# A change to a kernel

A Trainium2 kernel in raw Bass. Each change is traced through the code before it is run; then its result is given, and at the end why.

## The inputs

From the reference program:

~~~python
D_MODEL = 1024
BATCH = 1
SEQ = 256
DEPTH = 2
D_MIX = D_MODEL
HG_HEADS = 4
HG_DK = 128
HG_DV = 128
HG_W = HG_HEADS * HG_DV
HG_CHUNK = 64
NSA_HEADS = 8
NSA_KV_HEADS = 2
NSA_DH = 64
NSA_G = NSA_HEADS // NSA_KV_HEADS
NSA_W = NSA_HEADS * NSA_DH
KV_W = NSA_KV_HEADS * NSA_DH
CMP_BLOCK = 32
CMP_STRIDE = 16
CMP_HIDDEN = 128
SLC_BLOCK = 64
SLC_TOPK = 16
SLC_Q_BLOCK = 64
WINDOW = 512
Q_BLOCK = 128
FORCE_SCORE = 1e4
ROPE_THETA = 500000.0
ROPE_DIM = NSA_DH // 4
PLE_DIM = 256
RMS_EPS = 1e-6
IN_SPLITS = (HG_W,) * 5 + (NSA_W,) + (KV_W,) * 6 + (3 * NSA_HEADS, NSA_W)
IN_COLS = 5 * HG_W + NSA_W + 6 * KV_W + 3 * NSA_HEADS + NSA_W
N_EVEN = (DEPTH + 1) // 2
N_ODD = DEPTH // 2
LRU_WIDTH = D_MODEL // 2
LRU_HEADS = 8
LRU_HEAD_DIM = LRU_WIDTH // LRU_HEADS
LRU_CONV = 4
LRU_C = 8.0
LRU_MIN_RAD = 0.9
LRU_MAX_RAD = 0.999
SC_WIDTH = D_MODEL // 2
SC_CONV = 3
EVEN_IN = 2 * LRU_WIDTH + 3 * SC_WIDTH
SGU_WIDTH = D_MODEL // 2
SGU_HEADS = 8
CHUNK = 128
FOX_HEADS = 8
def setup_inputs(seed=0):
    out = dict(first_inputs(seed))
    for name, value in second_inputs(seed + 1).items():
        if name != "x":
            out[name + "_2"] = value
    return out
def setup_inputs(seed=0):
    import zlib
    import numpy as np
    out = dict(_drawn_inputs(seed))
    spreads = {}
    factors = {'hgrn_onorm_g': 4.602,
     'nsa_qnorm_g': 8.0,
     'nsa_knorm_g': 8.0,
     'cmp_pe': 4.902,
     'ple_norm_g': 5.378,
     'lru_ba_2': 8.0,
     'lru_bx_2': 5.257,
     'sgu_norm_2': 5.59,
     'fox_bf_2': 4.945,
     'sgu_b_2': 2.892}
    for name, (base, spread) in spreads.items():
        noise = np.random.default_rng([zlib.crc32(name.encode()), seed]).standard_normal(out[name].shape)
        drawn = base * np.exp(spread * noise) if base else spread * noise
        out[name] = __import__('jax').numpy.asarray(drawn.astype(out[name].dtype))
    for name, factor in factors.items():
        out[name] = (out[name] * factor).astype(out[name].dtype)
    return out
~~~

## The kernel

This version passes the check below. Parts that the changes do not touch are left out, as marked.

~~~python
from contextlib import ExitStack
import numpy as np
import concourse.bass as bass
from concourse import mybir
P = 128
T = 256
NT = T // P
D = 1024
ND = D // P
DEPTH = 2
HALF = 512
NH4 = HALF // P
IN1 = 4376
PLE = 256
FF = 2816
NFF = FF // P
# ... lines 17 to 21 left out
SLOTS = 3
PANEL = 2048
# ... lines 24 to 37 left out
def const_table():
    p = np.arange(P)
    parts = [("ident", np.eye(P)), ("ones", np.ones((P, P))),
# ... lines 41 to 73 left out
NCONST = max(a + n for a, n in CONST_COLS.values())
# ... lines 75 to 83 left out
NVEC = _n
NVT = (NVEC + P - 1) // P
# ... lines 86 to 106 left out
NKH = ND // 2
# ... lines 108 to 117 left out
    def put(key, src, c0, n, split=True):
# ... lines 119 to 134 left out
LOADS, LOAD_NO, SPLIT_NO = panel_plan()
# ... lines 136 to 139 left out
SPLIT_KEYS = list(SPLIT_NO)
def build(nc, a, out):
    fills = {}
    bank_fills = [0] * 8
    with ExitStack() as ctx:
# ... lines 145 to 147 left out
        def sem(name):
            if name not in sems:
                sems[name] = ctx.enter_context(nc.semaphore(name))
            return sems[name]
        PS = ctx.enter_context(nc.psum_tensor("ps", [P, 4096], F32))
        ps = [PS[:, 512 * b:512 * (b + 1)] for b in range(8)]
        psum_full = [sem(f"psum_full{b}") for b in range(8)]
        psum_free = [sem(f"psum_free{b}") for b in range(8)]
        panel_landed = [sem(f"panel_landed{s}") for s in range(SLOTS)]
        high_ready, low_ready = sem("panel_high_ready"), sem("panel_low_ready")
        panel_free = {}
        order_of = {}
        high_from = {}
        split_from = {}
        def v3(t, n, off=0):
            w = t.shape[1] - off
            return t[:, off:off + w].rearrange("p (n w) -> p n w", n=n)
        H = sb("residual", ND * T)
        XH, XL = sb("input_high", ND * T, F32R), sb("input_low", ND * T, F32R)
        SQ = sb("squares", ND * T)
        RAW = sb("panels", SLOTS * PANEL)
        HI, LO = sb("panels_high", SLOTS * PANEL, F32R), sb("panels_low", SLOTS * PANEL, F32R)
        Y = UW = XF = SQ
        RINV = sb("rinv", T)
        CN = sb("consts", NCONST)
        LM = sb("level_masks", NBLK_LVL * BLK, I32)
        AB = sb("decay_blocks", 8 * BLK)
        VC = sb("vectors", NVT * P)
        IDB = sb("ident_bf16", P, BF16)
        NGB = sb("causal_neg_bf16", P, BF16)
# ... lines 178 to 180 left out
        SPC = sb("lru_rate", 40)
        W2 = sb("cmp_w2", 256)
        FK = sb("forget_key", 2048)
# ... lines 184 to 190 left out
        QN = sb("q_nope", 1024)
        QP = sb("query", 1024)
        U = nc.alloc_sbuf_tensor_at("unscaled", [P, 4096], F32R, offset=unscaled_at)
        assert nc.sbuf_base == unscaled_at + 4 * 4096
        QR = sb("q_rope", 1024)
        AC = sb("decay_cross", 512)
        VT = sb("values_nsa", 512)
        GT = sb("nsa_gates", 48)
# ... lines 199 to 206 stand in the diff
        VCB = sb("cmp_values", 512)
        HID = sb("cmp_hidden", 64)
        HIDV = sb("cmp_hidden_rep", P)
        KC = sb("cmp_k", 64)
# ... lines 211 to 217 left out
        raw, high_slots, low_slots = ([t[:, s * PANEL:(s + 1) * PANEL] for s in range(SLOTS)] for t in (RAW, HI, LO))
        def const(name):
            at, n = CONST_COLS[name]
            return CN[:, at:at + n]
        def vec(name, n=0, m=1):
            at = VEC_AT[name] + n
            return VC[:, at:at + m]
        h3, xf3, sq3, xh3, xl3 = (v3(t, ND) for t in (H, XF, SQ, XH, XL))
        ident = const("ident")
# ... lines 227 to 244 left out
        xt = FK[:, :].rearrange("p (n d) -> p n d", n=NT)
# ... lines 246 to 248 left out
        vrows = v3(QN, 8)
# ... lines 250 to 252 left out
        def full(eng, name):
            b, k = fills[name]
            eng.wait_ge(psum_full[b], k + 1)
        def free(name):
            return psum_free[fills[name][0]]
        def drained(eng, name):
            b, k = fills[name]
            eng.wait_ge(psum_free[b], k + 1)
        def bank(name):
            return ps[fills[name][0]]
        agenda = {l: [] for l in range(2 * DEPTH)}
        normed_last = {}
        vec_dmas = []
        for name, rows in VEC_ROWS:
# ... lines 267 to 271 left out
            while done_rows < rows:
                at = VEC_AT[name] + done_rows
                n = min(rows - done_rows, P - at % P)
                for c0 in ((0, 64) if wide64 else (0,)):
# ... lines 276 to 285 stand in the diff
        sq_ready, sq_folded = sem("squares_ready"), sem("squares_folded")
        rinv_ready = sem("rinv_ready")
        xf_ready, xh_ready = sem("normed_f32_ready"), sem("normed_high_ready")
        xn_ready = sem("normed_ready")
# ... lines 290 to 324 left out
        gains = {2 * l: ("norm_g", 8 * l) for l in range(DEPTH)}
        gains.update({2 * DEPTH: ("mix0_norm_2", 0), 2 * DEPTH + 1: ("ffn_norm_2", 0),
                      2 * DEPTH + 2: ("mix1_norm_2", 0), 2 * DEPTH + 3: ("ffn_norm_2", 8)})
        unscaled_no = {n: i for i, n in enumerate(gains)}
        uh_ready, u_ready = sem("unscaled_high_ready"), sem("unscaled_ready")
        forget_gate_ready = sem("hg_forget_sigmoid_ready")
        lru_conv_ready = sem("lru_conv_ready")
        first_taps_done, gate_taps_ready = sem("ffn_first_taps_done"), sem("ffn_last_gate_taps_ready")
# ... lines 333 to 338 stand in the diff
        @block.tensor
        def _(pe):
            last_done = [None]
            def begin(name, b):
                k = bank_fills[b]
                bank_fills[b] += 1
                fills[name] = (b, k)
                if k > 0:
                    pe.wait_ge(psum_free[b], k)
                return ps[b]
            def done(name, ins):
                order_of[name] = len(order_of)
                ins.then_inc(psum_full[fills[name][0]], 1)
                last_done[0] = name
            next_split = [SLOTS]
            def release(key):
                b, k = fills[last_done[0]]
                freed(key, (psum_full[b], k + 1), order_of[last_done[0]])
# ... lines 357 to 368 left out
            def landed(key):
                n = LOAD_NO[key]
                pe.wait_ge(panel_landed[n % SLOTS], LANDED[n])
            def split(key):
                pe.wait_ge(low_ready, SPLIT_NO[key] + 1)
            def raw_panel(key, nk=ND, n=512):
                return raw[LOAD_NO[key] % SLOTS][:, 0:nk * n].rearrange("p (k n) -> p k n", k=nk)
            def parts(key, nk=ND, n=256):
                s = SPLIT_NO[key] % SLOTS
                return [t[s][:, 0:nk * n].rearrange("p (k n) -> p k n", k=nk) for t in (high_slots, low_slots)]
            def product3(dst, w, x, start, stop, **kw):
                pe.matmul(dst, w[1], x[0], start=start, stop=False if not kw else True, **kw)
                pe.matmul(dst, w[0], x[1], start=False, stop=False if not kw else True, **kw)
                return pe.matmul(dst, w[0], x[0], start=False, stop=stop, **kw)
            def chunk(dst, w, col, mixed=None, normed=None):
                for k in range(ND):
                    if mixed is not None:
                        pe.wait_ge(y_ready, 4 * mixed + k // 2 + 1)
                    if normed is not None:
                        pe.wait_ge(xn_ready, 8 * normed + k + 1)
# ... lines 389 to 402 left out
            def two_chunks(name, b, key, mixed=None, normed=None):
                begin(name, b)
                split(key)
                for j in range(2):
                    ins = chunk(ps[b][:, j * T:(j + 1) * T], parts(key), j * P, mixed if j == 0 else None,
                                normed if j == 0 else None)
                done(name, ins)
                release(key)
            def first_two(names, b, keys, nidx, sum_bank=0, sum_at=None):
                x = [(uh[k], ul[k]) if nidx in gains else (xh3[:, k, :], xl3[:, k, :]) for k in range(ND)]
                for i in range(2):
                    if names:
                        begin(names[i], b[i])
                    split(keys[i])
                    for k in range(ND):
                        if sum_at == (i, k):
                            folded_sum(nidx, sum_bank)
                        if i == 0 and nidx in gains:
                            pe.wait_ge(u_ready, 8 * unscaled_no[nidx] + k + 1)
                        elif i == 0:
                            pe.wait_ge(xn_ready, 8 * nidx + k + 1)
                        for j in range(2):
                            ins = product3(ps[b[i]][:, j * T:(j + 1) * T],
                                           [t[:, k, j * P:(j + 1) * P] for t in parts(keys[i])],
                                           x[k], k == 0 and j == 0, True, skip_group_check=True)
                    if names:
                        done(names[i], ins)
                        release(keys[i])
                    else:
                        ins.then_inc(psum_full[b[i]], 1)
# ... lines 433 to 449 left out
            def norm_sum(nidx, b=0, quarters=range(4)):
                for g in quarters:
                    if g == 0:
                        begin(f"ms{nidx}", b)
                    pe.wait_ge(sq_ready, 4 * nidx + g + 1)
                    for c in (2 * g, 2 * g + 1):
                        ins = pe.matmul(ps[b][:, 0:T], ones, sq3[:, c, :], start=(c == 0), stop=(c == ND - 1))
                    if g == 3:
# ... lines 458 to 478 stand in the diff
                    begin(f"{tag}S{r}_{u}", b[r])
                for n in range(NT):
                    w, c = (n + 1) * P, n * P
                    for r in range(2):
# ... lines 483 to 510 left out
            def values(tag, u, pidx, vals, o, start, close=None):
# ... lines 512 to 514 left out
                for r in range(2):
                    pe.matmul(o[64 * r:64 * r + 64, :], vals(0, r), pt_lo[bb][:, r, :],
                              start=start, stop=True, skip_group_check=True)
                    ins = pe.matmul(o[64 * r:64 * r + 64, P:T], vals(1, r), pt_hi[bb][:, r, :],
                                    start=False, stop=True, skip_group_check=True)
                if close:
                    done(close, ins)
# ... lines 522 to 546 stand in the diff
                    for m in range(DEPTH):
                        begin(f"p{m}", 1 + m)
                        for k in range(2):
                            for n in range(NT):
                                ins = pe.transpose(ps[1 + m][:, k * T + n * P:k * T + (n + 1) * P],
                                                   ptok[:, m * NT + n, k * P:(k + 1) * P], ident)
                        done(f"p{m}", ins)
                def level(n, g):
                    if n == 0:
                        pe.wait_ge(hg_ready, l + 1)
                        drained(pe, f"hq{g}_{l}")
# ... lines 558 to 758 left out
                def output_rows(g, ks):
# ... lines 760 to 763 left out
                    for j in range(2):
                        for k in ks:
                            pe.wait_ge(y_ready, 4 * l + k // 2 + 1)
                            ins = product3(ps[b][:, j * T:(j + 1) * T], [t[:, k, j * P:(j + 1) * P] for t in parts(key)],
                                           (xh3[:, k, :], xl3[:, k, :]), k == 0 and j == 0, True,
                                           skip_group_check=True)
# ... lines 770 to 818 left out
            for l in range(DEPTH):
                L = DEPTH + l
                todo = noting(L)
                if l == 0:
                    def panels(*names):
                        for name, b in names:
                            for g in range(2):
                                two_chunks(f"{name}{g}", b + g, (f"{name}{g}", L),
                                           normed=nidx if (name, g) == ("ga", 0) else None)
# ... lines 828 to 841 left out
                else:
# ... lines 843 to 896 left out
                    def output_rows(g, ks):
# ... lines 898 to 901 left out
                        for j in range(2):
                            for k in ks:
                                pe.wait_ge(y_ready, 4 * L + k // 2 + 1)
                                ins = product3(ps[b][:, j * T:(j + 1) * T], [t[:, k, j * P:(j + 1) * P] for t in parts(key)],
                                               (xh3[:, k, :], xl3[:, k, :]), k == 0 and j == 0, True,
                                               skip_group_check=True)
# ... lines 908 to 953 left out
                def down(par, i, close=False, first=False):
# ... lines 955 to 962 left out
                    for g in range(4):
                        if first:
                            begin(f"down{g}_{l}", 4 + g)
                        for j in range(2):
                            c = slice((2 * g + j) * P, (2 * g + j + 1) * P)
                            for k in range(2):
                                ins = product3(ps[4 + g][:, j * T:(j + 1) * T], [w[i][:, k, c] for i in range(2)],
                                               (gh3[par][:, k, :], gl3[par][:, k, :]),
                                               first and j == 0 and k == 0, True,
                                               skip_group_check=True)
# ... lines 973 to 1008 left out
            for g in range(4):
                n, c0 = g % 2, 4 * (g // 2)
                begin(f"out{g}", 1 + g)
                for j in range(4):
                    if n == 0:
                        pe.wait_ge(xf_ready, 8 * nidx + c0 + j + 1)
# ... lines 1015 to 1017 left out
        def _(act):
# ... lines 1019 to 1023 left out
            def f(dst, src, func, **kw):
                return nc.scalar.activation(dst, src, func, **kw)
            def copy_out(name, dst, src):
                full(act, name)
                nc.scalar.copy(dst, src).then_inc(free(name), 1)
            def high_part(n, slot, size=PANEL, when=None, landed=None):
                if landed is None:
                    landed = LANDED[n]
                act.wait_ge(panel_landed[n % SLOTS], landed)
                if when is not None:
                    act.wait_ge(*when)
                nc.scalar.copy(high_slots[slot][:, 0:size], raw[n % SLOTS][:, 0:size]).then_inc(high_ready, 1)
            next_high = [0]
            def split_high(place, most=len(SPLIT_KEYS)):
                while next_high[0] < most:
                    q = next_high[0]
                    key = SPLIT_KEYS[q]
                    if q >= SLOTS and split_from.get(q, 1 << 30) > place or len(key) == 3 and \
                            key not in (("gate", key[1], 0), ("value", key[1], 0)):
                        break
                    n = LOAD_NO[key]
                    high_part(n, q % SLOTS, panel_size(n), panel_free[SPLIT_KEYS[q - SLOTS]] if q >= SLOTS else None)
                    high_from[q] = place
                    next_high[0] += 1
            def split_after(name):
                split_high(order_of[name])
            def input_high(nidx):
                for c in range(ND):
                    act.wait_ge(xf_ready, 8 * nidx + c + 1)
                    nc.scalar.copy(xh3[:, c, :], xf3[:, c, :]).then_inc(xh_ready, 1)
            def mixed_high(m, names, quarters=range(4)):
                for g in quarters:
# ... lines 1056 to 1058 left out
                        drained(act, names[g - 2])
                    nc.scalar.copy(XH[:, g * 512:(g + 1) * 512], Y[:, g * 512:(g + 1) * 512]).then_inc(yh_ready, 1)
            def log_exp():
                nc.scalar.preload_act_table_set(LOG_EXP)
            def unscaled_high(nidx, g):
# ... lines 1064 to 1079 stand in the diff
                f(RINV[:, :], bank(f"ms{nidx}")[:, 0:T], ACT.Ln, bias=EPSC[:, 0:1],
                  scale=1.0 / D).then_inc(free(f"ms{nidx}"), 1)
                drained(act, f"ms{nidx}")
                f(RINV[:, :], RINV[:, :], ACT.Exp, scale=-0.5).then_inc(rinv_ready, 1)
                if nidx < 4 * DEPTH:
                    input_high(nidx)
            def head_rinv(names, dst, width, n):
                for j, name in enumerate(names):
                    full(act, name)
                    w = n // len(names)
                    f(dst[:, j * w:(j + 1) * w], bank(name)[:, 0:w], ACT.Ln, bias=EPSC[:, 0:1],
                      scale=1.0 / width).then_inc(free(name), 1)
# ... lines 1092 to 1104 left out
                    ins.then_inc(free(name), 1)
            def turned_copies(tag, u, pidx):
                bb = pidx % 2
                copy_out(f"{tag}A{u}", pt_lo[bb].rearrange("p r t -> p (r t)"), bank(f"{tag}A{u}")[:, :])
# ... lines 1109 to 1131 stand in the diff
                    squares(nidx, lambda g: act.wait_ge(h_ready, 4 * l + g - 3), quarters=(3,))
# ... lines 1133 to 1139 stand in the diff
                    f(KQ[:, s], FG[:, s], ACT.Sigmoid, scale=-1.0)
# ... lines 1141 to 1147 stand in the diff
                    split_after(f"hi{n}_{l}")
                if l == 0:
                    for m in range(DEPTH):
                        copy_out(f"p{m}", PTR[:, m * 512:(m + 1) * 512], bank(f"p{m}")[:, :])
                log_exp()
# ... lines 1153 to 1157 left out
                for place, step, *arg in agenda[l]:
                    if step == "copy" and arg[0] in tanh_dest:
# ... lines 1160 to 1164 left out
                        f(tanh_dest[arg[0]], dest[arg[0]], ACT.Tanh, scale=0.5).then_inc(gate_tanh_ready, 1)
                    elif step == "copy":
                        name, dst = f"{arg[0]}_{l}", dest[arg[0]]
                        copy_out(name, dst, bank(name)[:, 0:dst.shape[1]])
                        if arg[0] == "nq1":
                            drained(act, name)
                            f(SQ[:, 0:1024], QN[:, :], ACT.Square).then_inc(qsq_ready, 1)
# ... lines 1172 to 1180 left out
                    elif step == "k_square":
# ... lines 1182 to 1184 left out
                        f(UK[:, 0:512], KN[:, :], ACT.Square).then_inc(ksq_ready, 1)
                    elif step == "gates":
                        for n in range(NT):
# ... lines 1188 to 1190 left out
                            f(gates[:, n, :], bank(name)[:, 2 * P:VV], ACT.Exp, scale=-1.0).then_inc(free(name), 1)
# ... lines 1192 to 1197 left out
                    elif step == "hidden":
                        full(act, f"hid_{l}")
                        f(SS[:, 0:64], bank(f"hid_{l}")[:, 0:64], ACT.Exp, scale=-1.0).then_inc(hid_exp_ready, 1)
# ... lines 1201 to 1217 left out
                    elif step == "cmp_kv":
# ... lines 1219 to 1221 left out
                        f(KC[:, 32:64], KC[:, 0:32], ACT.Square).then_inc(kcsq_ready, 1)
                    elif step == "o_square":
# ... lines 1224 to 1226 left out
                        f(SQ[:, 0:1024], QP[:, :], ACT.Square).then_inc(osq_ready, 1)
# ... lines 1228 to 1275 left out
            for l in range(DEPTH):
                if l == 0:
# ... lines 1278 to 1307 left out
                    for c in range(4):
                        ins = f(QR[:, c * T:(c + 1) * T], HZ[:, c * T:(c + 1) * T], ACT.Tanh,
                                scale=SPC[:, 4 + c:5 + c])
# ... lines 1311 to 1395 left out
                def rounds(par, i, first=False, last=False):
# ... lines 1397 to 1416 left out
                    for half in range(2):
# ... lines 1418 to 1422 left out
                        for j in range(2):
# ... lines 1424 to 1426 left out
                            ins = f(glu[par][:, c, :], src, ACT.Identity,
                                    scale=VC[:, bass.ds(m + (w0 + 2 * 2 * NFF), 1)],
# ... lines 1429 to 1456 left out
            for g in range(4):
                n, c0 = g % 2, 512 * (g // 2)
# ... lines 1459 to 1464 left out
        def _(dve):
            steps = [0]
            V = nc.vector
            def step(ins):
                steps[0] += 1
                ins.then_inc(dve_step, 1)
            def settle():
                dve.wait_ge(dve_step, steps[0])
# ... lines 1473 to 1477 left out
            def normed(nidx, gain, g0):
                dve.wait_ge(rinv_ready, nidx + 1)
                if nidx > 0:
                    full(dve, normed_last[nidx - 1])
                def chunk_low(c):
                    dve.wait_ge(xh_ready, 8 * nidx + c + 1)
                    V.tensor_tensor(xl3[:, c, :], xf3[:, c, :], xh3[:, c, :].bitcast(F32),
                                    ALU.subtract).then_inc(xn_ready, 1)
                for c in range(ND):
                    V.scalar_tensor_tensor(xf3[:, c, :], h3[:, c, :], vec(gain, g0 + c), RINV[:, :],
                                           ALU.mult, ALU.mult).then_inc(xf_ready, 1)
                    if nidx < 4 * DEPTH and c > 0:
                        chunk_low(c - 1)
                if nidx < 4 * DEPTH:
                    chunk_low(ND - 1)
            def unscaled_low(nidx, g):
                for c in (2 * g, 2 * g + 1):
                    dve.wait_ge(uh_ready, 8 * unscaled_no[nidx] + c + 1)
                    V.scalar_tensor_tensor(ul[c], h3[:, c, :], vec(gains[nidx][0], gains[nidx][1] + c),
                                           uh[c].bitcast(F32), ALU.mult, ALU.subtract).then_inc(u_ready, 1)
# ... lines 1498 to 1503 left out
            def scale_out(name, dst, factor=None):
                full(dve, name)
                scaled(dst, bank(name)[:, :], factor).then_inc(free(name), 1)
            def mixed_low(m, i):
                s = slice(i * 512, (i + 1) * 512)
                dve.wait_ge(yh_ready, 4 * m + i + 1)
                V.tensor_tensor(XL[:, s], Y[:, s], XH[:, s].bitcast(F32), ALU.subtract).then_inc(y_ready, 1)
            def low_part(n, slot, count, size=PANEL):
                dve.wait_ge(high_ready, count)
                V.tensor_tensor(low_slots[slot][:, 0:size], raw[n % SLOTS][:, 0:size], high_slots[slot][:, 0:size].bitcast(F32),
                                ALU.subtract).then_inc(low_ready, 1)
            next_low = [0]
            def split_low(place, most=len(SPLIT_KEYS)):
                while next_low[0] < most and next_low[0] in high_from and high_from[next_low[0]] <= place:
                    q = next_low[0]
                    n = LOAD_NO[SPLIT_KEYS[q]]
                    low_part(n, q % SLOTS, q + 1, panel_size(n))
                    next_low[0] += 1
            def split_after(name):
                split_low(order_of[name])
# ... lines 1524 to 1547 left out
            def fold(nidx, g):
                dve.wait_ge(sq_ready, 4 * nidx + g + 1)
                settle()
                ins = V.tensor_tensor(SQ[:, 0:512], SQ[:, 0:512], SQ[:, g * 512:(g + 1) * 512], ALU.add)
                if g == 3:
                    ins.then_inc(sq_folded, 1)
                else:
                    step(ins)
# ... lines 1556 to 1573 left out
            def add_out(prefix, suffix, nidx):
# ... lines 1575 to 1585 left out
                if prefix == "down" and nidx < 4 * DEPTH:
                    for g in range(1, 4):
                        fold(nidx, g)
            V.memset(EPSC[:, 0:1], EPS)
            V.memset(EPSC[:, 1:2], 1.0).then_inc(eps_ready, 1)
# ... lines 1591 to 1610 stand in the diff
            for l in range(DEPTH):
                V.tensor_tensor(e[:, 4 * l:4 * l + 4], lb[:, 4 * l:4 * l + 4], mx, ALU.subtract)
# ... lines 1613 to 1618 stand in the diff
            for l in range(DEPTH):
                step(V.tensor_tensor(e[:, 4 * l:4 * l + 4], e[:, 4 * l:4 * l + 4], mx, ALU.mult))
            settle()
            V.tensor_tensor(LB[:, 0:4], e[:, 0:4], e[:, 0:4], ALU.subtract)
# ... lines 1623 to 1628 stand in the diff
                link(V.reciprocal(s, s))
                link(V.tensor_tensor(s, s, z, ALU.mult))
                link(V.tensor_tensor(s2, s, s, ALU.mult))
                link(V.tensor_scalar(q, s2, 1.0 / 19, None, ALU.mult))
# ... lines 1633 to 1640 left out
            for l in range(DEPTH):
# ... lines 1642 to 1646 left out
                for g in range(2):
                    split_after(f"hf{g}_{l}")
                dve.wait_ge(forget_gate_ready, 2 * l + 2)
                for c in range(4):
                    low, rest = LB[:, 4 * l + c:4 * l + c + 1], LB[:, 8 + 4 * l + c:8 + 4 * l + c + 1]
                    s = slice(c * T, (c + 1) * T)
                    step(V.tensor_scalar(FG[:, s], FG[:, s], rest, low, ALU.mult, ALU.add))
# ... lines 1654 to 1659 stand in the diff
                    full(dve, name)
                    if n == 0:
                        dve.wait_ge(masks_landed, 16)
                    ad4 = v3(AD, 8)[:, 4 * g:4 * g + 4, :]
# ... lines 1664 to 1859 left out
            for l in range(DEPTH):
# ... lines 1861 to 2018 left out
                def rounds(par, i, first=False, last=False):
# ... lines 2020 to 2045 left out
                    for back in (1, 2):
                        if back == 2:
                            dve.wait_ge(first_back_done, 2 * i + (par + 1 + FF_ROUNDS * l))
                        for half in (1,) if last else range(2):
# ... lines 2050 to 2056 left out
                            if back == 2:
                                ins.then_inc(first_taps_done if first else psum_free[2 * par + half], 1)
# ... lines 2059 to 2070 left out
                    V.tensor_tensor(gl3[par], hidden[par], gh3[par].bitcast(F32), ALU.subtract).then_inc(act_ready, 1)
# ... lines 2072 to 2077 left out
                next_low[0] = q0 + 3 * FF_ROUNDS
                split_after(f"ffn_up{l}")
                add_out("down", f"_{l}", nidx)
            normed(nidx, "final_norm_2", 0)
            for g in (1, 3):
                full(dve, f"out{g}")
# ... lines 2084 to 2090 stand in the diff
            def slot_empty(n):
                if n >= SLOTS:
                    key = LOADS[n - SLOTS][0]
                    if key in SPLIT_NO:
                        sp.wait_ge(low_ready, SPLIT_NO[key] + 1)
                    else:
                        sp.wait_ge(*panel_free[key])
            def load_panel(n):
                (name, l, *r), src, c0, cols = LOADS[n]
                slot_empty(n)
                w = {"gate": "ffn_up_2", "value": "ffn_up_2", "down": "ffn_down_2"}.get(src, src)
                w = a[w][l % DEPTH if a[w].shape[0] == DEPTH else 0]
                if src == "cmp_w1":
                    w, c0 = w[c0], 0
                elif src in ("gate", "value"):
                    c0 = r[0] * T + (FF if src == "value" else 0)
                elif src == "down":
                    w, c0, cols = w[r[0] * T:(r[0] + 1) * T], 0, D
                nk = w.shape[0] // P
                parts = [(c0, cols)] if len(LOADS[n][0]) == 3 else pieces(name, c0, cols)
                if name in BY_ROWS:
                    nk = NKH
                    w = w[int(name[-1]) * NKH * P:(int(name[-1]) + 1) * NKH * P]
                width, at = sum(m for _, m in parts), 0
                dst = raw[n % SLOTS][:, 0:nk * width].rearrange("p (k n) -> p k n", k=nk)
                for c, m in parts:
                    sp.dma_start(dst[:, :, at:at + m],
# ... lines 2118 to 2130 stand in the diff
            sp.dma_start(BF[0:8, 0:1], a["fox_bf_2"].rearrange("a h -> h a")).then_inc(bias_landed, 16)
            def ffn(l):
                n0, q0 = LOAD_NO[("gate", l, 0)], SPLIT_NO[("gate", l, 0)]
                def round_loads(par, i):
                    for kind in range(3):
                        n = n0 + 3 * par + 2 + kind
                        sp.wait_ge(low_ready, 6 * i + (q0 + 3 * par + kind))
# ... lines 2138 to 2144 left out
                        sp.dma_start(dst, src).then_inc(panel_landed[n % SLOTS], 16)
                for n in range(n0 + 2, n0 + 8):
                    load_panel(n)
                with sp.Fori(1, FF_ROUNDS // 2) as i:
                    round_loads(0, i)
# ... lines 2150 to 2156 stand in the diff
                    if l > 0:
                        b, k = fills[f"vc_{l - 1}"]
                        sp.wait_ge(psum_full[b], k + 1)
                    for c0, kv in ((0, 0), (64, 0), (P, 1)):
                        sp.dma_start(W2[:, c0:c0 + 64], a["cmp_w2"][l, kv]).then_inc(w2_landed, 16)
                if name == "vb0":
                    sp.wait_ge(bd_zeroed, 1)
                    for at, w in ((0, "lru_wa_2"), (512, "lru_wx_2")):
                        src = a[w][0].rearrange("(c r) i j -> r i c j", r=2)
                        for r in range(2):
                            dst = PB[64 * r:64 * r + 64, at:at + 512].rearrange("p (c m) -> p c m", c=4)
                            sp.dma_start(dst[:, :, 64 * r:64 * r + 64], src[r]).then_inc(bd_landed, 16)
# ... lines 2169 to 2177 left out
            for g in (1, 3):
                drained(sp, f"out{g}")
# ... lines 2180 to 2200 left out
~~~

## The check

Each version is built for the chip and then run in the instruction-level simulator with its race detector on. The run must end, and the outputs must be finite and agree with the reference within bounds. A version can fail by a data race, a semaphore race, a deadlock, NaN or inf, wrong values, a read of memory that it has not written, or a refusal by the build. The simulator fills memory that was never written with NaN and refuses most reads of bytes that still belong to an earlier tile.

## Change 1, to the kernel above

~~~diff
--- before.py
+++ after.py
@@ -199,8 +199,10 @@
         KN = sb("k_normed", 512)
         UK = sb("k_rope_terms", 1024)
         KZ = sb("k_padded", 2048)
+        first_low_at = nc.sbuf_base
         PB = sb("probs", 2 * 768)
         PT = sb("probs_t", 2 * 768)
+        U0L = nc.alloc_sbuf_tensor_at("first_unscaled_low", [P, ND * T], F32R, offset=first_low_at)
         SC = sb("cmp_scores", 256)
         SS = sb("small", 256)
         PCT = sb("cmp_probs_t", 256)
@@ -276,10 +278,14 @@
                     vec_dmas.append((at // P, at % P, n, c0, c0 + (64 if wide64 else P),
                                      src[done_rows:done_rows + n, :]))
                 done_rows += n
+        gain_dma, vec_dmas = vec_dmas[0], vec_dmas[1:]
         N_VEC_DMAS = len(vec_dmas)
         pool_vec_landed = sem("vectors_landed_by_pool")
-        const_landed, masks_landed = sem("const_landed"), sem("level_masks_landed")
-        x_landed, p_landed, vec_landed = sem("x_landed"), sem("p_landed"), sem("vec_landed")
+        ident_landed, const_landed, masks_landed = sem("ident_landed"), sem("const_landed"), sem("level_masks_landed")
+        x_landed = [sem(f"x_half{h}_landed") for h in range(2)]
+        p_landed, vec_landed, gain_rows_landed = sem("p_landed"), sem("vec_landed"), sem("first_gain_rows_landed")
+        half_landed, half_high, half_low = (sem("first_half_landed"), sem("first_half_high_ready"),
+                                            sem("first_half_low_ready"))
         w2_landed, bd_landed, sgu_landed = sem("cmp_w2_landed"), sem("lru_weights_landed"), sem("sgu_landed")
         bias_landed, bt_landed = sem("forget_bias_landed"), sem("sgu_bias_landed")
         eps_ready, bd_zeroed = sem("eps_ready"), sem("lru_weights_zeroed")
@@ -333,6 +339,8 @@
         ul, uh = ([U[:, (s * ND + c) * T:(s * ND + c + 1) * T] for c in range(ND)] for s in range(2))
         first_up = v3(KQ, 4)
         GH, GL = sb("ffn_hidden_high", 1024, F32R), sb("ffn_hidden_low", 1024, F32R)
+        first_uh = [(GH, GL)[c // 4][:, (c % 4) * T:(c % 4 + 1) * T] for c in range(ND)]
+        first_ul = [U0L[:, c * T:(c + 1) * T] for c in range(ND)]
         hidden = [v3(VH[:, par * 512:(par + 1) * 512], 2) for par in range(2)]
         gh3, gl3 = ([v3(t[:, par * 512:(par + 1) * 512], 2) for par in range(2)] for t in (GH, GL))
         block = ctx.enter_context(nc.Block())
@@ -458,21 +466,60 @@
                         done(f"ms{nidx}", ins)
             def folded_sum(nidx, b=0):
                 begin(f"ms{nidx}", b)
-                pe.wait_ge(sq_folded, nidx)
+                pe.wait_ge(sq_folded, nidx + 1)
                 for c in range(2):
                     ins = pe.matmul(ps[b][:, 0:T], ones, sq3[:, c, :], start=(c == 0), stop=(c == 1))
                 done(f"ms{nidx}", ins)
             def product(name, b, n, lhs, rhs):
                 begin(name, b)
                 done(name, pe.matmul(ps[b][:, 0:n], lhs, rhs, start=True, stop=True))
-            pe.wait_ge(const_landed, 16)
-            pe.wait_ge(x_landed, 32)
-            for g in range(4):
-                begin(f"x{g}", g)
-                for j in range(4):
-                    c, n = 2 * g + j // 2, j % 2
-                    ins = pe.transpose(ps[g][:, j * P:(j + 1) * P], xt[:, n, c * P:(c + 1) * P], ident)
-                done(f"x{g}", ins)
+            pe.wait_ge(ident_landed, 16)
+            pe.wait_ge(gain_rows_landed, 16)
+            begin("gain", 5)
+            done("gain", pe.transpose(ps[5][:, 0:16], vrows[0:16, 0, :], ident[0:16, 0:16]))
+            for h in range(2):
+                pe.wait_ge(x_landed[h], 16)
+                for g in (2 * h, 2 * h + 1):
+                    b = (0, 3, 4, 7)[g]
+                    begin(f"x{g}", b)
+                    for j in range(4):
+                        c, n = 2 * g + j // 2, j % 2
+                        ins = pe.transpose(ps[b][:, j * P:(j + 1) * P], xt[:, n, c * P:(c + 1) * P], ident)
+                    done(f"x{g}", ins)
+            def turn_vectors():
+                by_pool = len(vec_dmas[0::2])
+                pe.wait_ge(vec_landed, 16 * (N_VEC_DMAS - by_pool))
+                pe.wait_ge(pool_vec_landed, 16 * by_pool)
+                for g in range((NVT + 3) // 4):
+                    b = (0, 7)[g]
+                    begin(f"vec{g}", b)
+                    for j in range(min(4, NVT - 4 * g)):
+                        r = min(P, NVEC - (4 * g + j) * P)
+                        ins = pe.transpose(ps[b][:, j * P:j * P + r], vrows[0:r, 4 * g + j, :], ident[0:r, 0:r])
+                    done(f"vec{g}", ins)
+            def first_four():
+                for i, (name, key) in enumerate((f"{w}{g}", (f"{w}{g}", 0)) for w in ("hf", "hq") for g in range(2)):
+                    b = 1 + i
+                    begin(f"{name}_0", b)
+                    if i > 0:
+                        split(key)
+                    for k in range(ND):
+                        if i == 0:
+                            if k == 0:
+                                pe.wait_ge(half_low, 1)
+                            if k == NKH:
+                                split(key)
+                            pe.wait_ge(u_ready, k + 1)
+                        if (i, k) == (2, 4):
+                            folded_sum(0, 6)
+                        for j in range(2):
+                            ins = product3(ps[b][:, j * T:(j + 1) * T],
+                                           [t[:, k, j * P:(j + 1) * P] for t in parts(key)],
+                                           (first_uh[k], first_ul[k]), k == 0 and j == 0, True, skip_group_check=True)
+                    done(f"{name}_0", ins)
+                    release(key)
+                    if i == 1:
+                        turn_vectors()
             def scores(tag, u, q, keys, forget=None):
                 b = [2 * (u % 2) + 2 + r for r in range(2)]
                 for r in range(2):
@@ -522,25 +569,20 @@
             def output(tag, l):
                 for g in range(4):
                     two_chunks(f"{tag}{g}", 3 + g, (f"wo{g}", l), mixed=l if g == 0 else None)
-            norm_sum(0)
-            by_pool = len(vec_dmas[2::3])
-            pe.wait_ge(vec_landed, 16 * (N_VEC_DMAS - by_pool))
-            pe.wait_ge(pool_vec_landed, 16 * by_pool)
-            for g in range((NVT + 3) // 4):
-                begin(f"vec{g}", 4 + g)
-                for j in range(min(4, NVT - 4 * g)):
-                    r = min(P, NVEC - (4 * g + j) * P)
-                    ins = pe.transpose(ps[4 + g][:, j * P:j * P + r], vrows[0:r, 4 * g + j, :], ident[0:r, 0:r])
-                done(f"vec{g}", ins)
             def noting(l):
                 return lambda step: agenda[l].append((len(order_of) - 1, *step))
             nidx, pidx = 0, 0
             for l in range(DEPTH):
                 todo = noting(l)
-                first_two([f"hf{g}_{l}" for g in range(2)], (1, 2), [(f"hf{g}", l) for g in range(2)], nidx,
-                          0, (0, 7) if l > 0 else None)
-                for g in range(2):
-                    two_chunks(f"hq{g}_{l}", 3 + g, (f"hq{g}", l), normed=nidx if g == 0 else None)
+                if l == 0:
+                    first_four()
+                    pe.wait_ge(const_landed, 16)
+                    pe.wait_ge(xn_ready, ND)
+                else:
+                    first_two([f"hf{g}_{l}" for g in range(2)], (1, 2), [(f"hf{g}", l) for g in range(2)], nidx,
+                              0, (0, 7))
+                    for g in range(2):
+                        two_chunks(f"hq{g}_{l}", 3 + g, (f"hq{g}", l), normed=nidx if g == 0 else None)
                 tokens([f"hi{n}_{l}" for n in range(NT)], 5, [(f"hi{h}", l) for h in range(2)])
                 if l == 0:
                     pe.wait_ge(p_landed, 16)
@@ -1064,16 +1106,16 @@
                 for c in (2 * g, 2 * g + 1):
                     f(uh[c], h3[:, c, :], ACT.Identity, scale=vec(gains[nidx][0], gains[nidx][1] + c)).then_inc(uh_ready, 1)
             def squares(nidx, ready, between=None, quarters=range(4)):
-                if 3 in quarters and (nidx == 0 or nidx not in gains):
+                if 3 in quarters and nidx not in gains:
                     log_exp()
                 for g in quarters:
                     ready(g)
-                    if nidx > 0 and nidx in gains:
+                    if nidx in gains:
                         unscaled_high(nidx, g)
                     f(sq3[:, 2 * g:2 * g + 2, :], h3[:, 2 * g:2 * g + 2, :], ACT.Square).then_inc(sq_ready, 1)
                     if between and g < 3:
                         between(g)
-                if 3 in quarters and nidx > 0 and nidx in gains:
+                if 3 in quarters and nidx in gains:
                     log_exp()
             def norm(nidx):
                 full(act, f"ms{nidx}")
@@ -1109,23 +1151,42 @@
                 copy_out(f"{tag}B{u}", pt_hi[bb].rearrange("p r t -> p (r t)"), bank(f"{tag}B{u}")[:, 0:T])
                 b, k = fills[f"{tag}B{u}"]
                 turned[pidx] = (psum_full[b], k + 1)
-            act.dma_start(CN[:, :], a["const_table"]).then_inc(const_landed, 16)
-            for tile, r, n, c0, c1, src in vec_dmas[0::3]:
-                act.dma_start(vrows[r:r + n, tile, c0:c1], src).then_inc(vec_landed, 16)
+            act.dma_start(CN[:, 0:2 * P], a["const_table"][:, 0:2 * P]).then_inc(ident_landed, 16)
+            tile, r, n, c0, c1, src = gain_dma
+            act.dma_start(vrows[r:r + n, tile, c0:c1], src).then_inc(gain_rows_landed, 16)
             turned = {}
-            act.wait_ge(eps_ready, 1)
-            squares(0, lambda g: drained(act, f"x{g}"))
+            log_exp()
+            copy_out("gain", VC[:, 0:16], bank("gain")[:, 0:16])
+            drained(act, "gain")
+            for g in range(4):
+                full(act, f"x{g}")
+                for c in (2 * g, 2 * g + 1):
+                    f(first_uh[c], bank(f"x{g}")[:, (c % 2) * T:(c % 2 + 1) * T], ACT.Identity,
+                      scale=vec("norm_g", c)).then_inc(uh_ready, 1)
+                if g == 0:
+                    act.wait_ge(half_landed, 16)
+                    nc.scalar.copy(high_slots[0][:, 0:PANEL // 2], raw[0][:, 0:PANEL // 2]).then_inc(half_high, 1)
+                if g == 2:
+                    act.wait_ge(panel_landed[0], 16)
+                    nc.scalar.copy(high_slots[0][:, PANEL // 2:], raw[0][:, PANEL // 2:]).then_inc(high_ready, 1)
+                    high_from[0] = -1
+                    next_high[0] = 1
+            def first_squares(g):
+                drained(act, f"x{g}")
+                f(sq3[:, 2 * g:2 * g + 2, :], h3[:, 2 * g:2 * g + 2, :], ACT.Square).then_inc(sq_ready, 1)
             split_high(-1, 2)
+            first_squares(0)
+            split_high(-1)
+            for g in range(1, 4):
+                first_squares(g)
+            split_after("hf0_0")
             for g in range((NVT + 3) // 4):
-                n = min(512, NVEC - 512 * g)
-                copy_out(f"vec{g}", VC[:, 512 * g:512 * g + n], bank(f"vec{g}")[:, 0:n])
-            drained(act, f"vec{(NVT + 3) // 4 - 1}")
-            for g in range(4):
-                unscaled_high(0, g)
-            split_high(-1)
-            norm(0)
+                s, n = 16 if g == 0 else 0, min(512, NVEC - 512 * g)
+                copy_out(f"vec{g}", VC[:, 512 * g + s:512 * g + n], bank(f"vec{g}")[:, s:n])
             act.wait_ge(dve_part, 1)
             f(SPC[:, 8:20], SPC[:, 8:20], ACT.Exp).then_inc(act_part, 1)
+            split_after("hf1_0")
+            norm(0)
             nidx, pidx = 0, 0
             for l in range(DEPTH):
                 if l > 0:
@@ -1133,7 +1194,7 @@
                     split_after(f"pg3_{l - 1}")
                     norm(nidx)
                 nidx += 1
-                split_after(f"hf0_{l}")
+                split_after(f"hf0_{l}" if l > 0 else "hq0_0")
                 for g in range(2):
                     drained(act, f"hf{g}_{l}")
                     s = slice(g * 512, (g + 1) * 512)
@@ -1141,7 +1202,8 @@
                     f(FG[:, s], FG[:, s], ACT.Sigmoid).then_inc(forget_gate_ready, 1)
                     split_after(f"hf{g}_{l}")
                 for g in range(2):
-                    copy_out(f"hq{g}_{l}", QP[:, g * 512:(g + 1) * 512], bank(f"hq{g}_{l}")[:, :])
+                    if l > 0:
+                        copy_out(f"hq{g}_{l}", QP[:, g * 512:(g + 1) * 512], bank(f"hq{g}_{l}")[:, :])
                     split_after(f"hq{g}_{l}")
                 for n in range(NT):
                     copy_out(f"hi{n}_{l}", vh[:, n, :], bank(f"hi{n}_{l}")[:, :])
@@ -1591,20 +1653,34 @@
             for t in (AD, AB, KZ, KCZ):
                 V.memset(t[:, :], 0.0)
             step(V.memset(ZR[:, :], 0.0))
-            dve.wait_ge(const_landed, 16)
-            V.tensor_copy(IDB[:, :], ident)
-            step(V.tensor_copy(NGB[:, :], const("causal_neg")))
-            for g in range(4):
-                full(dve, f"x{g}")
+            def first_unscaled_low(g):
+                dve.wait_ge(uh_ready, 2 * g + 2)
+                for c in (2 * g, 2 * g + 1):
+                    V.scalar_tensor_tensor(first_ul[c], bank(f"x{g}")[:, (c % 2) * T:(c % 2 + 1) * T], vec("norm_g", c),
+                                           first_uh[c].bitcast(F32), ALU.mult, ALU.subtract).then_inc(u_ready, 1)
+            def residual_out(g):
                 V.tensor_copy(H[:, g * 512:(g + 1) * 512], bank(f"x{g}")[:, :]).then_inc(free(f"x{g}"), 1)
-            settle()
+            first_unscaled_low(0)
+            dve.wait_ge(half_high, 1)
+            V.tensor_tensor(low_slots[0][:, 0:PANEL // 2], raw[0][:, 0:PANEL // 2],
+                            high_slots[0][:, 0:PANEL // 2].bitcast(F32), ALU.subtract).then_inc(half_low, 1)
+            first_unscaled_low(1)
+            first_unscaled_low(2)
+            dve.wait_ge(high_ready, 1)
+            V.tensor_tensor(low_slots[0][:, PANEL // 2:], raw[0][:, PANEL // 2:],
+                            high_slots[0][:, PANEL // 2:].bitcast(F32), ALU.subtract).then_inc(low_ready, 1)
+            next_low[0] = 1
+            first_unscaled_low(3)
+            residual_out(0)
             split_low(-1, 2)
+            for g in range(1, 4):
+                residual_out(g)
+            split_low(-1)
+            for g in range(1, 4):
+                fold(0, g)
+            split_after("hf0_0")
             for g in range((NVT + 3) // 4):
                 drained(dve, f"vec{g}")
-            for g in range(4):
-                unscaled_low(0, g)
-            split_low(-1)
-            normed(0, "norm_g", 0)
             lb = vec("hgrn_lb", 0, 8)
             mx, e = LB[:, 16:20], SPC[:, 8:16]
             link(V.tensor_tensor(mx, lb[:, 0:4], lb[:, 4:8], ALU.max))
@@ -1613,6 +1689,7 @@
             lam = vec("lru_lambda_2", 0, 4)
             V.scalar_tensor_tensor(SPC[:, 16:20], lam, -1.0, lam, ALU.mult, ALU.min).then_inc(dve_part, 1)
             V.tensor_scalar(GQ[:, :], vec("nsa_qnorm_g", 0, 2), 0.125, None, ALU.mult)
+            split_after("hf1_0")
             dve.wait_ge(act_part, 1)
             link(V.tensor_tensor(mx, e[:, 0:4], e[:, 4:8], ALU.add))
             link(V.reciprocal(mx, mx))
@@ -1623,6 +1700,12 @@
             link(V.tensor_tensor(LB[:, 4:8], e[:, 0:4], e[:, 4:8], ALU.add))
             link(V.tensor_tensor(LB[:, 4:8], LB[:, 4:8], e[:, 0:4], ALU.subtract))
             link(V.tensor_scalar(LB[:, 8:16], LB[:, 0:8], -1.0, 1.0, ALU.mult, ALU.add))
+            normed(0, "norm_g", 0)
+            split_after("hq0_0")
+            def bf16_tables():
+                dve.wait_ge(const_landed, 16)
+                V.tensor_copy(IDB[:, :], ident)
+                step(V.tensor_copy(NGB[:, :], const("causal_neg")))
             def recurrence_rate():
                 z, s, s2, q = SPC[:, 16:20], SPC[:, 20:24], SPC[:, 24:28], SPC[:, 28:32]
                 link(V.tensor_scalar(s, z, 2.0, None, ALU.add))
@@ -1654,6 +1737,9 @@
                     ins = V.tensor_scalar(KQ[:, s], KQ[:, s], rest, None, ALU.mult)
                 ins.then_inc(hg_ready, 1)
                 if l == 0:
+                    for g in range(2):
+                        scale_out(f"hq{g}_0", QP[:, g * 512:(g + 1) * 512])
+                    bf16_tables()
                     recurrence_rate()
                 def level(n, g):
                     name = f"lv{n}_{g}_{l}"
@@ -2084,7 +2170,7 @@
                 V.tensor_copy(FK[:, g * 512:(g + 1) * 512], bank(f"out{g}")[:, :]).then_inc(free(f"out{g}"), 1)
         @block.gpsimd
         def _(pool):
-            for tile, r, n, c0, c1, src in vec_dmas[2::3]:
+            for tile, r, n, c0, c1, src in vec_dmas[0::2]:
                 pool.dma_start(vrows[r:r + n, tile, c0:c1], src).then_inc(pool_vec_landed, 16)
         @block.sync
         def _(sp):
@@ -2118,13 +2204,18 @@
                                  w[:, c:c + m].rearrange("(k p) n -> p k n", p=P)).then_inc(panel_landed[n % SLOTS], 16)
                     at += m
             xsrc = a["x"][0].rearrange("(n p) d -> p n d", p=P)
-            for h in range(NT):
-                sp.dma_start(xt[:, h, :], xsrc[:, h, :]).then_inc(x_landed, 16)
-            load_panel(0)
+            first = a["w_in"][0].rearrange("(k p) n -> p k n", p=P)
+            for h in range(2):
+                sp.dma_start(xt[:, :, HALF * h:HALF * (h + 1)], xsrc[:, :, HALF * h:HALF * (h + 1)]).then_inc(x_landed[h], 16)
+                c0 = LOADS[0][2]
+                sp.dma_start(v3(RAW, SLOTS * ND)[:, NKH * h:NKH * (h + 1), :],
+                             first[:, NKH * h:NKH * (h + 1), c0:c0 + T]).then_inc((half_landed, panel_landed[0])[h], 16)
             load_panel(1)
-            for tile, r, n, c0, c1, src in vec_dmas[1::3]:
+            load_panel(2)
+            for tile, r, n, c0, c1, src in vec_dmas[1::2]:
                 sp.dma_start(vrows[r:r + n, tile, c0:c1], src).then_inc(vec_landed, 16)
-            load_panel(2)
+            load_panel(3)
+            sp.dma_start(CN[:, 2 * P:], a["const_table"][:, 2 * P:]).then_inc(const_landed, 16)
             sp.dma_start(ptok.rearrange("p (l n) d -> p l n d", l=DEPTH),
                          a["p"][:, 0].rearrange("l (n p) d -> p l n d", p=P)).then_inc(p_landed, 16)
             sp.dma_start(LM[:, :], a["mask_table"]).then_inc(masks_landed, 16)
@@ -2150,7 +2241,7 @@
                     round_loads(1, i)
                 load_panel(n0 + 3 * FF_ROUNDS - 1)
             for n, (key, *_) in enumerate(LOADS):
-                if n >= SLOTS and (len(key) == 2 or key[0] != "down" and key[2] == 0):
+                if n > SLOTS and (len(key) == 2 or key[0] != "down" and key[2] == 0):
                     load_panel(n)
                 name, l, *r = key
                 if name == "cmp0":
~~~

### Trace

1. The hunks in order.
- `U0L` is laid over `PB`/`PT`.
- `vec_dmas[0]` becomes `gain_dma`. New semaphores appear for ident, the x halves, the gain rows and the half panel.
- `first_uh` sits in `GH`/`GL`, and `first_ul` in `U0L`.
- PE: `folded_sum` waits for `nidx + 1`. A gain transpose goes to bank 5, x to banks 0, 3, 4, 7, vectors to banks 0, 7, hf/hq to banks 1 to 4, and ms0 to bank 6.
- ACT: `squares` conditions, a new prologue, and the layer 0 hq copy removed.
- DVE: first low parts, residual copies, folds, later `normed(0)`, hq scaling and late bf16 tables.
- Pool and SP: DMA distribution, panel 0 by halves, and panel 3 loaded early (`n > SLOTS`).

2. Overlay size. `PB` and `PT` hold 1536 words each, 12288 bytes together. `U0L` holds 8·256 words, 8192 bytes, so it ends inside `PT`. How `alloc_sbuf_tensor_at` moves the base is not printed. The existing assertion after `U` holds whether the base stays or goes to the tensor's end. No fault can be read from this. `GH` and `GL` hold 1024 words each, exactly four chunks of 256.

3. Overlay lifetime. Does a probabilities write meet PE's read of `first_ul`? PE issues hf0, hf1, hq0, hq1, then tokens. A softmax or level result is available only after a later PE completion, and matmuls complete in order. The `GH`/`GL` writers printed are in the FFN. The printed initial memsets are `EPSC, AD, AB, KZ, KCZ, ZR`, which miss `PB` and `PT`. The location of `ptok` is left out.

4. x and gain. `x_landed[0]` covers columns 0:512, chunks 0 to 3, used by g = 0, 1. `x_landed[1]` covers chunks 4 to 7, used by g = 2, 3. The gain transpose waits for `ident_landed` and `gain_rows_landed`. ACT copies 16 columns to `VC` and waits on `drained(act, "gain")` before using them as scale. DVE uses the same columns after `uh_ready` 2g+2. The later vec0 copy starts at column 16, so it does not rewrite them. The length and place of the first vector entry are in omitted lines. The table starts with ident and ones, so `0:2 * P` covers both operands used before `const_landed`.

5. PSUM sharing in bank `x{g}`: do ACT and DVE read it together? ACT increments `uh_ready` after each of two reads. DVE waits for 2g+2 (2, 4, 6, 8), which is both. `residual_out(g)` then frees the bank. hq0 in bank 3 waits `psum_free[3] >= 1`, hq1 in bank 4 likewise, and vec0 and vec1 wait on banks 0 and 7. Different banks may be accessed together, as the Trainium skill's PSUM page states. No collision follows.

6. Panel 0 halves. `v3(RAW, 24)` has rows of 256 words, so rows 0:4 are words 0 to 1023, `PANEL // 2`. ACT waits for `half_landed` 16, copies and raises `half_high`. DVE subtracts and raises `half_low`. PE waits `half_low` at k = 0 and `low_ready` 1 at k = 4. The second half lands on `panel_landed[0]` = 16, and panel 3 on the same semaphore makes 32 if each has one piece, the total `LANDED` had. Does SP overwrite raw slot 0 early? `slot_empty(3)` waits `low_ready >= 1`, from the second DVE subtraction. The first is earlier in VectorE's strict FIFO, and the pipeline flush that the Trainium skill's VectorE page gives between ops puts it first.

7. Order numbers: gain 0, x0 to x3 1 to 4, hf0 5, hf1 6, then vec, ms0, hq0, hq1. ACT's `split_high(-1, 2)` takes q = 1, and `split_high(-1)` takes q = 2. q = 3 comes after hf0 with `panel_free[hf0]` = (psum_full[1], 1). DVE's counts are `high_ready` 1, 2, 3, 4 in the same sequence. Between them, `first_squares(0)` needs bank 0 freed, and `residual_out(0)` stands before DVE's q = 1 wait. `first_squares(1..3)` need residual copies that precede the folds. No cycle.

8. Vectors and q = 4. PE turns vectors after hf1. ACT copies them, then waits `dve_part`. DVE reaches `dve_part` after draining them, then waits `high_ready` 5. ACT performs that split after its exp and `act_part`, and DVE's `act_part` wait follows. Can panel 4 land? SP's loop loads n = 4 after `low_ready >= 2`, and n = 5 after 3. Should hi be unsplit, the next panel, n = 6, needs only hq1's `low_ready` 4. This closes either way for that ordering.

9. ms0. `fold(0, 1..3)` wait `sq_ready` 2, 3, 4 with `settle` between additions. The last raises `sq_folded` to 1, matching `nidx + 1`, and later norms shift by one equally. PE sums bank 6 at (i, k) = (2, 4). ACT's `norm(0)` waits for it after its hf1 split and does not need hq0. `normed(0)` overwrites `SQ` after `rinv_ready`, which depends on PE's sum. Its reads of `H` are ordered by the same chain, since ACT squared `H` after DVE's free increments.

10. The removed `eps_ready` wait: is `EPSC` readable in `norm(0)`? ACT waits `drained(act, f"x{g}")`, raised by DVE copies issued after both memsets, and also `dve_part`. DVE's `fold` calls `settle` on steps after those memsets. Ordered.

11. Tokens. PE waits `xn_ready >= 8` and `const_landed`. Bank 5 was freed by ACT's gain copy and bank 6 by `norm(0)`. DVE's `split_after("hq0_0")` waits on ACT's split, done after `norm(0)`. Tokens depend on completed normed data, these banks and the split hi panels. No return edge is found.

12. hq. PE's inputs are gain·x, so the result needs RINV. `scale_out("hq{g}_0", ...)` applies the same scaling routine as the unscaled path. The ACT copy is skipped only at l = 0, so each bank gets one free increment. PE level waits `drained(pe, hq)`, total 2 in bank 3. DVE's later reads of `QP` follow `bf16_tables` with `step` and `recurrence_rate`. The bodies of `link` and `scaled` are left out.

13. bf16 tables. They are now written after hq and wait `const_landed`, from a DMA queued after panel 3. SP reaches that without needing DVE's layer work. The consumers of `IDB` and `NGB` are in omitted lines. The score phase comes after recurrence results that DVE handles later than `bf16_tables`. Nothing printed reads them before that.

14. SP and the vector lists. Pool takes `[0::2]`, SP `[1::2]`, and the counts agree with `16 * by_pool` and the remainder. Panels 0 to 3 are loaded once, and the loop starts at 4. In the printed prologue SP blocks only on `low_ready >= 1`. The six extra semaphores are few.

15. Weighing. No printed line gives a cycle, an early overwrite or a wrong scale. The riskiest new access is PE's read of `first_ul` in memory shared with `PB`/`PT`, closed for the printed writers by PE program order before any attention product. The position of `ptok`, the tables' readers and the allocator's base remain unseen. The forecast is that the version passes.

Verdict before the run: it passes the check (chance of passing: 80 in 100).

### Result

The version passed the check. It also gave the right result on a Trainium2 chip.

## Why change 1 passed

A near version failed with a data race:

~~~text
PsumBankConflict: PSUM bank conflict (core 0): DVE READ(ps) and the earlier Activation READ(ps) both use PSUM bank 0, partitions 0-31, and nothing orders them: the earlier instruction is Activation instruction #5 and engine DVE is only synchronized with Activation instructions through #4.
Prior Instruction I-7034 : ACT Activation out=[dt.float32r@ffn_hidden_high_set+256:[[1024, 128], [1, 256]]] in=[dt.float32@ps_set+256:[[4096, 128], [1, 256]], 0, dt.float32@vectors_set+1:[[640, 128], [1, 1]], 0] func=ActivationFunctionType.Identity  update:S[unscaled_high_ready]++1
[cut]
~~~

From that version to this one:

~~~diff
--- before.py
+++ after.py
@@ -1655,6 +1655,6 @@
             step(V.memset(ZR[:, :], 0.0))
             def first_unscaled_low(g):
+                dve.wait_ge(uh_ready, 2 * g + 2)
                 for c in (2 * g, 2 * g + 1):
-                    dve.wait_ge(uh_ready, c + 1)
                     V.scalar_tensor_tensor(first_ul[c], bank(f"x{g}")[:, (c % 2) * T:(c % 2 + 1) * T], vec("norm_g", c),
                                            first_uh[c].bitcast(F32), ALU.mult, ALU.subtract).then_inc(u_ready, 1)
~~~

The riskiest place is the prologue, where ACT and DVE both read each `x{g}` bank. A bank holds two chunks. ACT reads each in turn for `first_uh[c]` and adds one to `uh_ready`. DVE then reads the same bank for `first_ul[c]`. In `first_unscaled_low`, `dve.wait_ge(uh_ready, 2 * g + 2)` stands before the loop, so DVE starts on the `x{g}` bank only after both ACT reads are complete: counts 2, 4, 6, 8. `residual_out(g)` follows on DVE and then frees the bank.

The near version waited `c + 1` inside the loop. For g = 0 that let DVE read chunk 0 at count 1, while ACT's read of chunk 1 in bank 0 had no order with it. The message shows exactly this: a DVE read against Activation instruction #5, whose input is `ps_set+256` and whose scale is `vectors_set+1`, with DVE synchronized only through #4. Chunk-wise data dependence was satisfied, yet the bank was shared.

The deciding rule is in the Trainium skill's PSUM page and in the message: two engines must not access one bank and quadrant together, reads against reads and different columns included. The near version on a chip is not run. The passing version gave the right result on one.

The trace in hindsight. Step 5 decided it: it put ACT's two reads per bank against DVE's wait of 2g+2 and found both complete. Its counts 2, 4, 6, 8 recompute. 

Step 15 ranked the overlay of `U0L` on `PB`/`PT` as riskiest, whereas the near version broke at step 5's place. Steps 2, 3, 4, 12 and 13 left something to omitted lines: the allocator's base, the place of `ptok`, the first vector entry, the bodies of `link` and `scaled`, and the readers of `IDB` and `NGB`. The pass settles those doubts for this build and these inputs. Step 6 leaned on the VectorE flush; the same page warns that the flush is no visibility fence.

To carry over. When a change lets ScalarE and VectorE both read a PSUM bank holding several chunks, check that the second engine's wait covers every access the first makes to that bank and quadrant, not only the chunk it is about to use.
